# A change to a kernel

A Trainium2 kernel in Tile for eight cores. Each change is traced through the code before it is run; then its result is given, and at the end why.

## The inputs

From the reference program:

~~~python
D_MODEL = 1024
BATCH = 1
SEQ = 256
DEPTH = 1
D_MIX = D_MODEL
D_A = D_MIX // 2
D_B = D_MIX - D_A
HEAD_CH = 64
N_HEADS_A = D_A // HEAD_CH
N_HEADS_B = D_B // HEAD_CH
CONV_A_WIDTH = 3
CONV_B_WIDTH = 31
D_IN = 3 * D_A + 2 * D_B
N_GROUPS = 4
EXPERTS_PER_GROUP = 8
N_EXPERTS = N_GROUPS * EXPERTS_PER_GROUP
TOP_K_IN_GROUP = 2
D_EXPERT = D_MODEL // 2
EPS = 1e-6
kernel_name = "hybrid_shortconv_conformer_hmoe_encoder"
_drawn_inputs = setup_float32
def setup_float32(seed: int = 0) -> dict:
    key = jax.random.key(0)
    ks = jax.random.split(key, 20)
    f32 = jnp.float32
    nrm = lambda k, shape, scale: jax.random.normal(k, shape, f32) * scale
    L = DEPTH
    return {
        "x": jax.random.normal(ks[0], (BATCH, SEQ, D_MODEL), f32),
        "norm_mix_g": 1.0 + nrm(ks[1], (L, D_MODEL), 0.02),
        "w_in": nrm(ks[2], (L, D_MODEL, D_IN), D_MODEL ** -0.5),
        "conv_a_w": nrm(ks[3], (L, CONV_A_WIDTH, D_A), CONV_A_WIDTH ** -0.5),
        "conv_b_w": nrm(ks[4], (L, CONV_B_WIDTH, D_B), CONV_B_WIDTH ** -0.5),
        "conv_b_bias": nrm(ks[5], (L, D_B), 0.02),
        "ln_b_g": 1.0 + nrm(ks[6], (L, D_B), 0.02),
        "ln_b_b": nrm(ks[7], (L, D_B), 0.02),
        "beta_a": 1.0 + nrm(ks[8], (L, D_A), 0.02),
        "beta_b": 1.0 + nrm(ks[9], (L, D_B), 0.02),
        "w_out": nrm(ks[10], (L, D_MIX, D_MODEL), D_MIX ** -0.5),
        "norm_ffn_g": 1.0 + nrm(ks[11], (L, D_MODEL), 0.02),
        "w_route_group": nrm(ks[12], (L, D_MODEL, N_GROUPS), D_MODEL ** -0.5),
        "b_route_group": nrm(ks[13], (L, N_GROUPS), 0.01),
        "w_route_expert": nrm(ks[14], (L, D_MODEL, N_EXPERTS), D_MODEL ** -0.5),
        "b_route_expert": nrm(ks[15], (L, N_EXPERTS), 0.01),
        "w1": nrm(ks[16], (L, N_EXPERTS, D_MODEL, D_EXPERT), D_MODEL ** -0.5),
        "w3": nrm(ks[17], (L, N_EXPERTS, D_MODEL, D_EXPERT), D_MODEL ** -0.5),
        "w2": nrm(ks[18], (L, N_EXPERTS, D_EXPERT, D_MODEL), D_EXPERT ** -0.5),
        "norm_final_g": 1.0 + nrm(ks[19], (D_MODEL,), 0.02),
    }
def setup_float32(seed=0):
    import zlib
    import numpy as np
    out = dict(_drawn_inputs(seed))
    spreads = {}
    factors = {'ln_b_g': 3.265,
     'ln_b_b': 3.61,
     'beta_a': 3.465,
     'beta_b': 3.23,
     'norm_ffn_g': 2.863,
     'b_route_group': 8.0,
     'b_route_expert': 4.232,
     'norm_final_g': 2.838}
    for name, (base, spread) in spreads.items():
        noise = np.random.default_rng([zlib.crc32(name.encode()), seed]).standard_normal(out[name].shape)
        drawn = base * np.exp(spread * noise) if base else spread * noise
        out[name] = __import__('jax').numpy.asarray(drawn.astype(out[name].dtype))
    for name, factor in factors.items():
        out[name] = (out[name] * factor).astype(out[name].dtype)
    return out
def setup_inputs():
    return {k: jnp.asarray(v).astype(jnp.bfloat16) for k, v in setup_float32(0).items()}
~~~

## The kernel

This version passes the check below.

~~~python
import numpy as np
import ml_dtypes
import concourse.bass as bass
from concourse import mybir
BF = mybir.dt.bfloat16
F32 = mybir.dt.float32
ALU = mybir.AluOpType
ACT = mybir.ActivationFunctionType
AX = mybir.AxisListType
ALL = ("core_a", "core_b", "hbm")
GROUP = [list(range(8))]
EPS = 1e-6
NEG = 1.0e30
CAP = 64
def input_shard_spec():
    e = (None, ALL, None, None)
    v = (None, ALL)
    return {
        "w1": e, "w3": e, "w2": e,
        "w_out": (None, None, ALL),
        "conv_a_w": (None, None, ALL), "conv_b_w": (None, None, ALL),
        "conv_b_bias": v, "ln_b_g": v, "ln_b_b": v, "beta_a": v, "beta_b": v,
        "w_route_group": (None, ALL, None), "w_route_expert": (None, ALL, None),
    }
def _consts():
    t = np.arange(128)
    ident = np.eye(128)
    upper = (t[:, None] < t[None, :]).astype(np.float64)
    ones = np.ones((128, 128))
    first = np.zeros((128, 128))
    first[0] = 1.0
    stack = (t[:, None] % 64 == np.arange(64)[None, :]).astype(np.float64)
    iota = np.broadcast_to(np.arange(64)[None, :], (128, 64))
    same = ((t[:, None] // 64 == t[None, :] // 64) & (t[:, None] % 16 == t[None, :] % 16)).astype(np.float64)
    sel = (((t[None, :] // 16) % 4) == t[:, None]).astype(np.float64)
    eighth = ident / 8.0
    parts = [ident, upper, ones, first, stack, iota, same, sel, eighth]
    return np.concatenate(parts, axis=1).astype(ml_dtypes.bfloat16)
def kernel(tc, ins, outs):
    nc = tc.nc
    out = outs[0]
    V, A, G, T, S = nc.vector, nc.scalar, nc.gpsimd, nc.tensor, nc.sync
    ctab = nc.inline_tensor(_consts(), name="ctab")
    pid = nc.partition_id()
    def exchange(dst, src, stream, repeat=None, rearrange=None, sizes=None):
        with tc.collective(replica_groups=GROUP, shared_outs=[dst], sems=1, stream=stream) as cc:
            (sem,) = cc.sems
            n = cc.remote_dma_broadcast_einops(dst, src, remote_sem=sem, repeat=repeat, rearrange=rearrange, sizes=sizes)
            cc.wait_inc(sem, n, acquire=[dst])
            return cc.last_trigger
    with tc.sbuf_pool(name="sb", bufs=1) as pool, tc.psum_pool(name="ps", bufs=1) as psum:
        def sb(name, shape, dt=F32):
            return pool.tile(shape, dt, name=name)
        def ps(name, bank, shape, dt=F32):
            return psum.tile(shape, dt, name=name, tag=f"b{bank}")
        xt = sb("xt", [128, 2, 1024], BF)
        xv = ins["x"][0].rearrange("(i p) d -> p i d", p=128)
        cb = sb("cb", [128, 1024], BF)
        gm = sb("gm", [16, 128], BF)
        wt = sb("wt", [128, 2, 8, 2, 64], BF)
        wab = sb("wab", [128, 8, 64], BF)
        wv = ins["w_in"][0].rearrange("(j p) (s c) -> p j s c", p=128, c=512)
        S.dma_start(out=cb[:, 0:128], in_=ctab[:, 0:128])
        for i in range(2):
            S.dma_start(out=xt[:, i, :], in_=xv[:, i, :])
        S.dma_start(out=gm[0:8, :], in_=ins["norm_mix_g"][0].rearrange("(j p) -> j p", p=128))
        taps = sb("taps", [34, 128], BF)
        A.dma_start(out=gm[8:16, :], in_=ins["norm_ffn_g"][0].rearrange("(j p) -> j p", p=128))
        A.dma_start(out=taps[0:31, 0:64], in_=ins["conv_b_w"][0])
        A.dma_start(out=taps[31:34, 0:64], in_=ins["conv_a_w"][0])
        rowt = sb("rowt", [128, 356], BF)
        G.memset(rowt[:], 0.0)
        ngr = sb("ngr", [128, 256], BF)
        G.memset(ngr[:], 0.0)
        off = {"conv_b_bias": 256, "ln_b_g": 0, "ln_b_b": 64, "beta_a": 128, "beta_b": 192,
               "b_route_group": 320, "b_route_expert": 324}
        for nm, o in off.items():
            G.dma_start(out=rowt[0:1, o:o + ins[nm].shape[1]], in_=ins[nm][0:1])
        wr = sb("wr", [128, 36], BF)
        wo = sb("wo", [128, 16, 128], BF)
        wov = ins["w_out"][0].rearrange("(k p) d -> p k d", p=64)
        for seg, dst in ((4, wt[:, 1, :, 0, :]), (2, wt[:, 1, :, 1, :]), (3, wt[:, 0, :, 0, :]), (0, wt[:, 0, :, 1, :]),
                         (1, wab[:])):
            S.dma_start(out=dst, in_=wv[:, :, seg, bass.ds(pid * 64, 64)])
            if seg == 2:
                S.dma_start(out=cb[:, 128:], in_=ctab[:, 128:])
        S.dma_start(out=wr[:, 0:4], in_=ins["w_route_group"][0])
        S.dma_start(out=wr[:, 4:36], in_=ins["w_route_expert"][0])
        S.dma_start(out=wo[0:64], in_=wov)
        S.dma_start(out=ngr[0:4, :], in_=ins["norm_final_g"][:].rearrange("(k d) -> k d", d=256))
        V.tensor_copy(wo[64:128], wo[0:64])
        w1t, w3t, w2t = [], [], []
        for e in range(4):
            w1t.append(sb(f"w1_{e}", [128, 8, 512], BF))
            w3t.append(sb(f"w3_{e}", [128, 8, 512], BF))
            w2t.append(sb(f"w2_{e}", [128, 4, 1024], BF))
        for e in range(4):
            for t, nm in ((w1t, "w1"), (w3t, "w3")):
                src = ins[nm][0, e].rearrange("(j p) f -> p j f", p=128)
                for j in range(8):
                    S.dma_start(out=t[e][:, j, :], in_=src[:, j, :])
        for e in range(4):
            src = ins["w2"][0, e].rearrange("(k p) d -> p k d", p=128)
            for k in range(4):
                for h in range(2):
                    S.dma_start(out=w2t[e][:, k, h * 512:(h + 1) * 512], in_=src[:, k, h * 512:(h + 1) * 512])
        ident, upper, ones, first = (cb[:, k * 128:(k + 1) * 128] for k in range(4))
        stack, iota = cb[:, 512:576], cb[:, 576:640]
        same, sel4, eighth = cb[:, 640:768], cb[:, 768:896], cb[:, 896:1024]
        neghalf = sb("neghalf", [128, 4])
        G.memset(neghalf[:], -0.5)
        ones_f = sb("ones_f", [128, 128])
        G.memset(ones_f[:], 1.0)
        def rpow(name, src, scale, eps, n):
            a = sb(name + "a", [128, n])
            V.tensor_scalar(out=a[:], in0=src, scalar1=scale, scalar2=eps, op0=ALU.mult, op1=ALU.add)
            b = sb(name + "b", [128, n])
            G.tensor_tensor(out=b[:], in0=a[:], in1=neghalf[:, 0:n], op=ALU.pow)
            return b
        ss = sb("ss", [128, 2])
        junk = sb("junk", [128, 1024], BF)
        for i in range(2):
            A.activation(out=junk[:], in_=xt[:, i, :], func=ACT.Square, accum_out=ss[:, i:i + 1])
        r1 = rpow("r1", ss[:], 1.0 / 1024, EPS, 2)
        xps = [ps(f"xps{k}", k, [128, 4, 256], BF) for k in range(2)]
        for j in range(8):
            for i in range(2):
                T.transpose(xps[j // 4][:, j % 4, i * 128:(i + 1) * 128], xt[:, i, j * 128:(j + 1) * 128], ident)
        gps = ps("gps", 5, [128, 16], BF)
        T.transpose(gps[:], gm[:], cb[0:16, 0:16])
        gT = sb("gT", [128, 16])
        V.tensor_copy(gT[:], gps[:])
        xhi = sb("xhi", [128, 8, 256], BF)
        xlo = sb("xlo", [128, 8, 256], BF)
        for j in range(8):
            src = xps[j // 4][:, j % 4, :]
            A.mul(xhi[:, j, :], src, gT[:, j:j + 1])
            V.scalar_tensor_tensor(out=xlo[:, j, :], in0=src, scalar=gT[:, j:j + 1], in1=xhi[:, j, :],
                                   op0=ALU.mult, op1=ALU.subtract)
        t1 = ps("t1", 2, [128, 256])
        t2 = ps("t2", 3, [128, 256])
        ab = ps("ab", 4, [128, 2, 64])
        for t, w in ((t2, 1), (t1, 0)):
            for n, src in enumerate((xhi, xlo)):
                for j in range(8):
                    T.matmul(t[:], wt[:, w, j].rearrange("p a c -> p (a c)"), src[:, j, :],
                             start=n == 0 and j == 0, stop=n == 1 and j == 7)
        for n, src in enumerate((xhi, xlo)):
            for j in range(8):
                for i in range(2):
                    T.matmul(ab[:, i, :], src[:, j, i * 128:(i + 1) * 128], wab[:, j, :],
                             start=n == 0 and j == 0 and i == 0, stop=n == 1 and j == 7 and i == 1, skip_group_check=True)
        dg = sb("dg", [128, 2, 128])
        rbp = ps("rbp", 6, [128, 256])
        for i in range(2):
            V.tensor_scalar(out=dg[:, i, :], in0=ident, scalar1=r1[:, i:i + 1], scalar2=None, op0=ALU.mult)
            T.matmul(rbp[:, i * 128:(i + 1) * 128], ones_f[:], dg[:, i, :], start=True, stop=True)
        rb = sb("rb", [128, 256])
        A.copy(rb[:], rbp[:])
        V.tensor_copy(taps[:, 64:128], taps[:, 0:64])
        tps = ps("tps", 5, [128, 34], BF)
        T.transpose(tps[:], taps[:], cb[0:34, 0:34])
        tapT = sb("tapT", [128, 34], BF)
        V.tensor_scalar(out=tapT[:, 0:31], in0=tps[:, 0:31], scalar1=0.5, scalar2=None, op0=ALU.mult)
        V.tensor_copy(tapT[:, 31:34], tps[:, 31:34])
        dk = sb("dk", [128, 34, 64], BF)
        G.tensor_tensor(out=dk[:], in0=stack.unsqueeze(1).to_broadcast([128, 34, 64]),
                        in1=tapT[:].unsqueeze(2).to_broadcast([128, 34, 64]), op=ALU.mult)
        bcp = ps("bcp", 7, [128, 356])
        T.matmul(bcp[:], first, rowt[:], start=True, stop=True)
        bc = sb("bc", [128, 356])
        A.copy(bc[:], bcp[:])
        lng, lnb, bta, btb = (bc[:, k * 64:(k + 1) * 64] for k in range(4))
        nfp = ps("nfp", 7, [128, 256])
        T.matmul(nfp[:], sel4, ngr[:], start=True, stop=True)
        nf = sb("nf", [128, 256])
        A.copy(nf[:], nfp[:])
        wrf = sb("wrf", [128, 36])
        G.tensor_copy(wrf[:], wr[:])
        gown = sb("gown", [128, 1])
        V.tensor_copy(gown[:], gT[:, bass.ds(pid + 8, 1)])
        xs = sb("xs", [128, 2, 128], BF)
        V.tensor_copy(xs[:], xt[:, :, bass.ds(pid * 128, 128)])
        xop = ps("xop", 5, [128, 256], BF)
        for i in range(2):
            T.transpose(xop[:, i * 128:(i + 1) * 128], xs[:, i, :], ident)
        xo = sb("xo", [128, 256], BF)
        A.copy(xo[:], xop[:])
        uhl = sb("uhl", [128, 286], BF)
        chl = sb("chl", [128, 258], BF)
        G.memset(uhl[:], 0.0)
        G.memset(chl[:], 0.0)
        t2r = sb("t2r", [128, 256])
        V.tensor_tensor(out=t2r[:], in0=t2[:], in1=rb[:], op=ALU.mult)
        th = sb("th", [64, 256])
        A.activation(out=th[:], in_=t2r[0:64, :], func=ACT.Tanh, scale=0.5)
        t1r = sb("t1r", [128, 256])
        V.tensor_tensor(out=t1r[:], in0=t1[:], in1=rb[:], op=ALU.mult)
        u = sb("u", [64, 256])
        V.scalar_tensor_tensor(out=u[:], in0=th[:], scalar=1.0, in1=t1r[0:64, :], op0=ALU.add, op1=ALU.mult)
        A.copy(uhl[0:64, 15:271], u[:])
        V.tensor_tensor(out=uhl[64:128, 15:271], in0=u[:], in1=uhl[0:64, 15:271], op=ALU.subtract)
        ca = sb("ca", [128, 256])
        G.tensor_tensor(out=ca[64:128, :], in0=t1r[64:128, :], in1=t2r[64:128, :], op=ALU.mult)
        G.tensor_copy(chl[64:128, 1:257], ca[64:128, :])
        V.tensor_tensor(out=chl[0:64, 1:257], in0=ca[64:128, :], in1=chl[64:128, 1:257], op=ALU.subtract)
        ub = ps("ub", 0, [128, 2, 64])
        for i in range(2):
            T.matmul(ub[:, i, :], first, rowt[:, 256:320], start=True, stop=False)
            for k in range(31):
                T.matmul(ub[:, i, :], uhl[:, i * 128 + k:i * 128 + k + 128], dk[:, k, :], start=False, stop=k == 30)
        bst = sb("bst", [128, 2, 6])
        for i in range(2):
            V.bn_stats(out=bst[:, i, :], in_=ub[:, i, :])
        ball = sb("ball", [128, 8, 12])
        exchange(ball[:], bst[:].rearrange("p i s -> p (i s)"), "e1", repeat="R p f -> S p R f")
        ua = ps("ua", 1, [128, 2, 64])
        for i in range(2):
            for k in range(3):
                T.matmul(ua[:, i, :], chl[:, i * 128 + k:i * 128 + k + 128], dk[:, 31 + k, :], start=k == 0, stop=k == 2)
        abr = sb("abr", [128, 2, 64])
        ya = sb("ya", [128, 2, 64])
        for i in range(2):
            A.mul(abr[:, i, :], ab[:, i, :], r1[:, i:i + 1])
        V.tensor_tensor(out=ya[:], in0=ua[:], in1=abr[:], op=ALU.mult)
        def head(name, y, gain, eps, bank):
            hs = sb(name + "ss", [128, 2])
            hj = sb(name + "j", [128, 64])
            for i in range(2):
                A.activation(out=hj[:], in_=y[:, i, :], func=ACT.Square, accum_out=hs[:, i:i + 1])
            yg = sb(name + "g", [128, 2, 64])
            V.tensor_tensor(out=yg[:], in0=y[:], in1=gain.unsqueeze(1).to_broadcast([128, 2, 64]), op=ALU.mult)
            rs = rpow(name + "r", hs[:], 1.0 / 64, eps, 2)
            hl = sb(name + "hl", [128, 2, 2, 64], BF)
            yn = sb(name + "n", [128, 2, 64])
            for i in range(2):
                A.mul(hl[:, i, 0, :], yg[:, i, :], rs[:, i:i + 1])
                V.scalar_tensor_tensor(out=hl[:, i, 1, :], in0=yg[:, i, :], scalar=rs[:, i:i + 1], in1=hl[:, i, 0, :],
                                       op0=ALU.mult, op1=ALU.subtract)
            yp = ps(name + "p", bank, [128, 256], BF)
            for i in range(2):
                T.transpose(yp[:, i * 128:(i + 1) * 128], hl[:, i].rearrange("p h c -> p (h c)"), ident)
            yT = sb(name + "T", [128, 256], BF)
            V.tensor_copy(yT[:], yp[:])
            return yT
        yaT = head("ya_", ya, bta, EPS, 5)
        e2a = sb("e2a", [128, 8, 256], BF)
        exchange(e2a[:], yaT[:], "e2a", repeat="R p f -> S p R f")
        mv = sb("mv", [128, 2, 2])
        for i in range(2):
            V.bn_aggr(out=mv[:, i, :], in_=ball[:, :, i * 6:(i + 1) * 6])
        rl = rpow("rl", mv[:, :, 1], 1.0, EPS, 2)
        zg = sb("zg", [128, 2, 64])
        z = sb("z", [128, 2, 64])
        for i in range(2):
            V.scalar_tensor_tensor(out=zg[:, i, :], in0=ub[:, i, :], scalar=mv[:, i, 0:1], in1=lng,
                                   op0=ALU.subtract, op1=ALU.mult)
        for i in range(2):
            V.scalar_tensor_tensor(out=z[:, i, :], in0=zg[:, i, :], scalar=rl[:, i:i + 1], in1=lnb,
                                   op0=ALU.mult, op1=ALU.add)
        thz = sb("thz", [128, 2, 64])
        A.activation(out=thz[:], in_=z[:], func=ACT.Tanh, scale=0.5)
        yb = sb("yb", [128, 2, 64])
        V.scalar_tensor_tensor(out=yb[:], in0=thz[:], scalar=1.0, in1=z[:], op0=ALU.add, op1=ALU.mult)
        ybT = head("yb_", yb, btb, 4 * EPS, 6)
        e2b = sb("e2b", [128, 8, 256], BF)
        exchange(e2b[:], ybT[:], "e2b", repeat="R p f -> S p R f")
        xmp = ps("xmp", 2, [128, 256])
        T.matmul(xmp[:], ident, xo[:], start=True, stop=False)
        for R in range(8):
            T.matmul(xmp[:], wo[:, R, :], e2a[:, R, :], start=False, stop=False)
        for R in range(8):
            T.matmul(xmp[:], wo[:, 8 + R, :], e2b[:, R, :], start=False, stop=R == 7)
        xg = sb("xg", [128, 256])
        A.mul(xg[:], xmp[:], gown[:])
        sq = sb("sq", [128, 256])
        A.activation(out=sq[:], in_=xmp[:], func=ACT.Square)
        xmb = sb("xmb", [128, 256], BF)
        V.tensor_copy(xmb[:], xmp[:])
        lgp = ps("lgp", 4, [128, 2, 37])
        for i in range(2):
            T.matmul(lgp[:, i, 0:36], xg[:, i * 128:(i + 1) * 128], wrf[:], start=True, stop=True)
            T.matmul(lgp[:, i, 36:37], sq[:, i * 128:(i + 1) * 128], ones_f[:, 0:1], start=True, stop=True)
        lgs = sb("lgs", [128, 74])
        V.tensor_copy(lgs[:], lgp[:].rearrange("p i c -> p (i c)"))
        lga = sb("lga", [128, 8, 74])
        exchange(lga[:], lgs[:], "e3a", repeat="R p f -> S p R f")
        xtp = ps("xtp", 3, [128, 2, 128], BF)
        for i in range(2):
            T.transpose(xtp[:, i, :], xmb[:, i * 128:(i + 1) * 128], ident)
        xtk = sb("xtk", [128, 256], BF)
        A.copy(xtk[:], xtp[:].rearrange("p i d -> p (i d)"))
        xm = sb("xm", [128, 8, 2, 128], BF)
        exchange(xm[:].rearrange("p r i d -> p r (i d)"), xtk[:], "e3b", repeat="R p f -> S p R f")
        s2 = sb("s2", [128, 2])
        lgv = lga[:].rearrange("p r (i c) -> p i c r", c=37)
        V.tensor_reduce(out=s2[:], in_=lgv[:, :, 36, :], axis=AX.X, op=ALU.add)
        r2 = rpow("r2", s2[:], 1.0 / 1024, EPS, 2)
        raw = sb("raw", [128, 2, 36])
        V.tensor_reduce(out=raw[:], in_=lgv[:, :, 0:36, :], axis=AX.X, op=ALU.add)
        L = sb("L", [128, 2, 36])
        for i in range(2):
            V.scalar_tensor_tensor(out=L[:, i, :], in0=raw[:, i, :], scalar=r2[:, i:i + 1], in1=bc[:, 320:356],
                                   op0=ALU.mult, op1=ALU.add)
        gmx = sb("gmx", [128, 2])
        V.tensor_reduce(out=gmx[:], in_=L[:, :, 0:4], axis=AX.X, op=ALU.max)
        dgr = sb("dgr", [128, 2, 4])
        V.tensor_tensor(out=dgr[:], in0=L[:, :, 0:4], in1=gmx[:].unsqueeze(2).to_broadcast([128, 2, 4]), op=ALU.subtract)
        pen = sb("pen", [128, 2, 4])
        V.tensor_scalar(out=pen[:], in0=dgr[:], scalar1=0.0, scalar2=-NEG, op0=ALU.is_lt, op1=ALU.mult)
        le = sb("le", [128, 2, 4, 8])
        V.tensor_tensor(out=le[:], in0=L[:, :, 4:36].rearrange("p i (g e) -> p i g e", g=4),
                        in1=pen[:].unsqueeze(3).to_broadcast([128, 2, 4, 8]), op=ALU.add)
        top = sb("top", [128, 2, 8])
        for i in range(2):
            V.max(out=top[:, i, :], in_=le[:, i].rearrange("p g e -> p (g e)"))
        lel = sb("lel", [128, 2, 4])
        V.tensor_copy(lel[:], le[:].rearrange("p i g e -> p i (g e)")[:, :, bass.ds(pid * 4, 4)])
        sel = sb("sel", [128, 2, 4])
        V.tensor_tensor(out=sel[:], in0=lel[:], in1=top[:, :, 1:2].to_broadcast([128, 2, 4]), op=ALU.is_ge)
        selb = sb("selb", [128, 2, 4], BF)
        V.tensor_copy(selb[:], sel[:])
        pp = ps("pp", 5, [128, 3, 4])
        T.matmul(pp[:, 0, :], upper, selb[:, 0, :], start=True, stop=True)
        T.matmul(pp[:, 1, :], ones, selb[:, 0, :], start=True, stop=False)
        T.matmul(pp[:, 1, :], upper, selb[:, 1, :], start=False, stop=True)
        T.matmul(pp[:, 2, :], ones, selb[:, 0, :], start=True, stop=False)
        T.matmul(pp[:, 2, :], ones, selb[:, 1, :], start=False, stop=True)
        sr2 = sb("sr2", [128, 2, 4])
        V.tensor_tensor(out=sr2[:], in0=sel[:], in1=r2[:].unsqueeze(2).to_broadcast([128, 2, 4]), op=ALU.mult)
        pos = sb("pos", [128, 3, 4])
        V.tensor_copy(pos[:], pp[:])
        P = sb("P", [128, 2, 4, CAP], BF)
        for i in range(2):
            for e in range(4):
                V.tensor_scalar(out=P[:, i, e, :], in0=iota, scalar1=pos[:, i, e:e + 1], scalar2=sr2[:, i, e:e + 1],
                                op0=ALU.is_equal, op1=ALU.mult)
        eg = sb("eg", [128, 2, 4])
        A.activation(out=eg[:], in_=dgr[:], func=ACT.Exp)
        dl = sb("dl", [128, 2, 5])
        V.tensor_tensor(out=dl[:, :, 0:4], in0=lel[:], in1=top[:, :, 0:1].to_broadcast([128, 2, 4]), op=ALU.subtract)
        V.tensor_tensor(out=dl[:, :, 4:5], in0=top[:, :, 1:2], in1=top[:, :, 0:1], op=ALU.subtract)
        ex = sb("ex", [128, 2, 5])
        A.activation(out=ex[:], in_=dl[:], func=ACT.Exp)
        sg = sb("sg", [128, 2])
        V.tensor_reduce(out=sg[:], in_=eg[:], axis=AX.X, op=ALU.add)
        den = sb("den", [128, 2])
        V.scalar_tensor_tensor(out=den[:], in0=ex[:, :, 4], scalar=1.0, in1=sg[:], op0=ALU.add, op1=ALU.mult)
        rden = sb("rden", [128, 2])
        V.reciprocal(out=rden[:], in_=den[:])
        wgt = sb("wgt", [128, 2, 4])
        V.tensor_tensor(out=wgt[:], in0=ex[:, :, 0:4], in1=rden[:].unsqueeze(2).to_broadcast([128, 2, 4]), op=ALU.mult)
        V.tensor_tensor(out=wgt[:], in0=wgt[:], in1=sel[:], op=ALU.mult)
        Pw = sb("Pw", [128, 2, 4, CAP], BF)
        for i in range(2):
            for e in range(4):
                G.tensor_scalar(out=Pw[:, i, e, :], in0=iota, scalar1=pos[:, i, e:e + 1], scalar2=wgt[:, i, e:e + 1],
                                op0=ALU.is_equal, op1=ALU.mult)
        outp = [[ps(f"out{i}{h}", i * 2 + h, [128, 512]) for h in range(2)] for i in range(2)]
        for i in range(2):
            for h in range(2):
                T.matmul(outp[i][h][:], eighth, xm[:, 4 * h:4 * h + 4, i, :], start=True, stop=False)
        XT = sb("XT", [128, 8, 256], BF)
        for q in range(4):
            gp = ps(f"gp{q}", 4 + q, [128, 2, 256])
            for jj in range(2):
                j = 2 * q + jj
                for i in range(2):
                    T.matmul(gp[:, jj, :], xm[:, j, i, :], P[:, i].rearrange("p e s -> p (e s)"), start=i == 0, stop=i == 1)
                if jj == 0:
                    A.mul(XT[:, j, :], gp[:, jj, :], gT[:, 8 + j:9 + j])
                else:
                    V.tensor_scalar(out=XT[:, j, :], in0=gp[:, jj, :], scalar1=gT[:, 8 + j:9 + j], scalar2=None, op0=ALU.mult)
        pwp = ps("pwp", 4, [128, 2, 256], BF)
        for i in range(2):
            for pr in range(2):
                T.transpose(pwp[:, pr, i * 128:(i + 1) * 128], Pw[:, i, 2 * pr:2 * pr + 2, :].rearrange("p e s -> p (e s)"), ident)
        PwT = sb("PwT", [128, 2, 256], BF)
        V.tensor_copy(PwT[:], pwp[:])
        acts = []
        for e in range(4):
            hp = ps(f"hp{e}", 4 + (e + 1) % 4, [128, 2, 4, CAP])
            for n, w in enumerate((w1t[e], w3t[e])):
                for fc in range(4):
                    for j in range(8):
                        T.matmul(hp[:, n, fc, :], w[:, j, fc * 128:(fc + 1) * 128], XT[:, j, e * CAP:(e + 1) * CAP],
                                 start=j == 0, stop=j == 7)
            sl = sb(f"sl{e}", [128, 4, CAP])
            A.activation(out=sl[:], in_=hp[:, 0], func=ACT.Silu)
            ac = sb(f"ac{e}", [128, 4, CAP], BF)
            V.tensor_tensor(out=ac[:], in0=hp[:, 1], in1=sl[:], op=ALU.mult)
            acts.append(ac)
        ysb = sb("ysb", [128, 2, 2, 512], BF)
        for pr in range(2):
            yps = [ps(f"y{pr}{h}", 4 + 2 * pr + h, [128, 512]) for h in range(2)]
            for h in range(2):
                for k in range(4):
                    for s in range(2):
                        T.matmul(yps[h][s * 64:(s + 1) * 64, :], acts[2 * pr + s][:, k, :],
                                 w2t[2 * pr + s][:, k, h * 512:(h + 1) * 512], start=k == 0, stop=k == 3)
                if h == 0:
                    A.copy(ysb[:, pr, h, :], yps[h][:])
                else:
                    V.tensor_copy(ysb[:, pr, h, :], yps[h][:])
        ob = sb("ob", [128, 8, 256], BF)
        for i in range(2):
            for h in range(2):
                for pr in range(2):
                    T.matmul(outp[i][h][:], PwT[:, pr, i * 128:(i + 1) * 128], ysb[:, pr, h, :], start=False, stop=pr == 1)
                dst = ob[:, 4 * i + 2 * h:4 * i + 2 * h + 2, :].rearrange("p q d -> p (q d)")
                if h == 0:
                    A.copy(dst, outp[i][h][:])
                else:
                    V.tensor_copy(dst, outp[i][h][:])
        rcv = sb("rcv", [128, 8, 256], BF)
        exchange(rcv[:], ob[:], "e4", rearrange="R (S a) q d -> S (q a) R d")
        fp = ps("fp", 4, [128, 256])
        for R in range(8):
            T.matmul(fp[:], ident, rcv[:, R, :], start=R == 0, stop=R == 7)
        fj = sb("fj", [128, 256])
        fss = sb("fss", [128, 1])
        A.activation(out=fj[:], in_=fp[:], func=ACT.Square, accum_out=fss[:])
        samef = sb("samef", [128, 128])
        G.tensor_copy(samef[:], same)
        qp = ps("qp", 5, [128, 1])
        T.matmul(qp[:], samef[:], fss[:], start=True, stop=True)
        rf = rpow("rf", qp[:], 1.0 / 1024, EPS, 1)
        fin = sb("fin", [128, 256], BF)
        V.scalar_tensor_tensor(out=fin[:], in0=fp[:], scalar=rf[:], in1=nf[:], op0=ALU.mult, op1=ALU.mult)
        fo = sb("fo", [128, 8, 256], BF)
        exchange(fo[:], fin[:], "e5", repeat="R (q a) d -> S (R a) q d", sizes={"a": 16, "q": 8})
        S.dma_start(out=out[0].rearrange("(i p) d -> p i d", p=128), in_=fo[:].rearrange("p (i k) d -> p i (k d)", i=2))
~~~

## The check

Each version is built for the chip and then run in the instruction-level simulator with its race detector on. The run must end, and the outputs must be finite and agree with the reference within bounds. A version can fail by a data race, a semaphore race, a deadlock, NaN or inf, wrong values, a read of memory that it has not written, or a refusal by the build. The simulator fills memory that was never written with NaN and refuses most reads of bytes that still belong to an earlier tile. Tile gives a tile its slot at its first write; tiles of one tag take their slots in the order in which the code first writes them, while other ready work may be reordered; a deadlock over slots is found when the kernel is built. The race detector takes semaphore waits and drains, with what follows from them, as order. Queue order serves between TensorE's matmuls and transposes, except in the row-tile case below; on another engine it does not order a compute instruction's write after an earlier compute instruction's read, whatever the distance. It also counts as data races, when nothing orders them, two engines on one PSUM bank and 32-partition quadrant, reads included; two matmuls from different row tiles of one tiling mode into one bank and quadrant; and two Pool instructions in which different Q7 cores both read or both write the same 16 partitions, the cores being counted from each operand's start partition. A wait on an engine's compute instruction covers its earlier compute instructions. Most reads of SBUF or PSUM bytes last written under another tensor's name are refused, padding included.

## Change 1, to the kernel above

~~~diff
--- before.py
+++ after.py
@@ -26,22 +26,24 @@
     t = np.arange(128)
     ident = np.eye(128)
     upper = (t[:, None] < t[None, :]).astype(np.float64)
-    ones = np.ones((128, 128))
-    first = np.zeros((128, 128))
-    first[0] = 1.0
     stack = (t[:, None] % 64 == np.arange(64)[None, :]).astype(np.float64)
     iota = np.broadcast_to(np.arange(64)[None, :], (128, 64))
     same = ((t[:, None] // 64 == t[None, :] // 64) & (t[:, None] % 16 == t[None, :] % 16)).astype(np.float64)
     sel = (((t[None, :] // 16) % 4) == t[:, None]).astype(np.float64)
-    eighth = ident / 8.0
-    parts = [ident, upper, ones, first, stack, iota, same, sel, eighth]
+    rsum = np.zeros((128, 2, 32))
+    for u in range(2):
+        rsum[t, u, u * 16 + t % 16] = 1.0
+    parts = [ident, upper, stack, iota, same, sel, rsum.reshape(128, 64)]
     return np.concatenate(parts, axis=1).astype(ml_dtypes.bfloat16)
 def kernel(tc, ins, outs):
     nc = tc.nc
     out = outs[0]
     V, A, G, T, S = nc.vector, nc.scalar, nc.gpsimd, nc.tensor, nc.sync
     ctab = nc.inline_tensor(_consts(), name="ctab")
-    pid = nc.partition_id()
+    def after(inst, *others):
+        for o in others:
+            tc.add_manual_dep(inst.ins, o.ins.name, mybir.DependencyInfo(mybir.DependencyClass.NoSync, mybir.DependencyReason.DATA), reason="order")
+        return inst
     def exchange(dst, src, stream, repeat=None, rearrange=None, sizes=None):
         with tc.collective(replica_groups=GROUP, shared_outs=[dst], sems=1, stream=stream) as cc:
             (sem,) = cc.sems
@@ -55,23 +57,26 @@
             return psum.tile(shape, dt, name=name, tag=f"b{bank}")
         xt = sb("xt", [128, 2, 1024], BF)
         xv = ins["x"][0].rearrange("(i p) d -> p i d", p=128)
-        cb = sb("cb", [128, 1024], BF)
+        cb = sb("cb", [128, 704], BF)
         gm = sb("gm", [16, 128], BF)
         wt = sb("wt", [128, 2, 8, 2, 64], BF)
         wab = sb("wab", [128, 8, 64], BF)
         wv = ins["w_in"][0].rearrange("(j p) (s c) -> p j s c", p=128, c=512)
-        S.dma_start(out=cb[:, 0:128], in_=ctab[:, 0:128])
+        taps = sb("taps", [34, 128], BF)
+        A.dma_start(out=cb[:, 0:128], in_=ctab[:, 0:128])
         for i in range(2):
             S.dma_start(out=xt[:, i, :], in_=xv[:, i, :])
-        S.dma_start(out=gm[0:8, :], in_=ins["norm_mix_g"][0].rearrange("(j p) -> j p", p=128))
-        taps = sb("taps", [34, 128], BF)
+        A.dma_start(out=gm[0:8, :], in_=ins["norm_mix_g"][0].rearrange("(j p) -> j p", p=128))
         A.dma_start(out=gm[8:16, :], in_=ins["norm_ffn_g"][0].rearrange("(j p) -> j p", p=128))
-        A.dma_start(out=taps[0:31, 0:64], in_=ins["conv_b_w"][0])
-        A.dma_start(out=taps[31:34, 0:64], in_=ins["conv_a_w"][0])
+        pid = nc.partition_id()
+        warm = sb("warm", [128, 512], BF)
+        V.memset(warm[:], 0.0)
         rowt = sb("rowt", [128, 356], BF)
-        G.memset(rowt[:], 0.0)
         ngr = sb("ngr", [128, 256], BF)
-        G.memset(ngr[:], 0.0)
+        G.dma_start(out=taps[0:31, 0:64], in_=ins["conv_b_w"][0])
+        G.dma_start(out=taps[31:34, 0:64], in_=ins["conv_a_w"][0])
+        V.memset(rowt[:], 0.0)
+        V.memset(ngr[:], 0.0)
         off = {"conv_b_bias": 256, "ln_b_g": 0, "ln_b_b": 64, "beta_a": 128, "beta_b": 192,
                "b_route_group": 320, "b_route_expert": 324}
         for nm, o in off.items():
@@ -82,13 +87,11 @@
         for seg, dst in ((4, wt[:, 1, :, 0, :]), (2, wt[:, 1, :, 1, :]), (3, wt[:, 0, :, 0, :]), (0, wt[:, 0, :, 1, :]),
                          (1, wab[:])):
             S.dma_start(out=dst, in_=wv[:, :, seg, bass.ds(pid * 64, 64)])
-            if seg == 2:
-                S.dma_start(out=cb[:, 128:], in_=ctab[:, 128:])
+        S.dma_start(out=cb[:, 128:], in_=ctab[:, 128:])
+        S.dma_start(out=wo[0:64], in_=wov)
         S.dma_start(out=wr[:, 0:4], in_=ins["w_route_group"][0])
         S.dma_start(out=wr[:, 4:36], in_=ins["w_route_expert"][0])
-        S.dma_start(out=wo[0:64], in_=wov)
         S.dma_start(out=ngr[0:4, :], in_=ins["norm_final_g"][:].rearrange("(k d) -> k d", d=256))
-        V.tensor_copy(wo[64:128], wo[0:64])
         w1t, w3t, w2t = [], [], []
         for e in range(4):
             w1t.append(sb(f"w1_{e}", [128, 8, 512], BF))
@@ -99,44 +102,61 @@
                 src = ins[nm][0, e].rearrange("(j p) f -> p j f", p=128)
                 for j in range(8):
                     S.dma_start(out=t[e][:, j, :], in_=src[:, j, :])
-        for e in range(4):
-            src = ins["w2"][0, e].rearrange("(k p) d -> p k d", p=128)
-            for k in range(4):
-                for h in range(2):
+        for h in range(2):
+            for e in range(4):
+                src = ins["w2"][0, e].rearrange("(k p) d -> p k d", p=128)
+                for k in range(4):
                     S.dma_start(out=w2t[e][:, k, h * 512:(h + 1) * 512], in_=src[:, k, h * 512:(h + 1) * 512])
-        ident, upper, ones, first = (cb[:, k * 128:(k + 1) * 128] for k in range(4))
-        stack, iota = cb[:, 512:576], cb[:, 576:640]
-        same, sel4, eighth = cb[:, 640:768], cb[:, 768:896], cb[:, 896:1024]
+        ident, upper = cb[:, 0:128], cb[:, 128:256]
+        stack, iota = cb[:, 256:320], cb[:, 320:384]
+        same, sel4 = cb[:, 384:512], cb[:, 512:640]
+        rsum = [cb[:, 640 + 32 * u:672 + 32 * u] for u in range(2)]
+        ones = sb("ones", [128, 128], BF)
+        G.memset(ones[:], 1.0)
+        first = sb("first", [128, 128], BF)
+        G.memset(first[:], 0.0)
+        G.memset(first[0:1, :], 1.0)
+        eighth = sb("eighth", [128, 128], BF)
+        G.tensor_scalar(out=eighth[:], in0=ident, scalar1=0.125, scalar2=None, op0=ALU.mult)
         neghalf = sb("neghalf", [128, 4])
         G.memset(neghalf[:], -0.5)
         ones_f = sb("ones_f", [128, 128])
         G.memset(ones_f[:], 1.0)
+        last_pow = [None]
         def rpow(name, src, scale, eps, n):
             a = sb(name + "a", [128, n])
             V.tensor_scalar(out=a[:], in0=src, scalar1=scale, scalar2=eps, op0=ALU.mult, op1=ALU.add)
             b = sb(name + "b", [128, n])
-            G.tensor_tensor(out=b[:], in0=a[:], in1=neghalf[:, 0:n], op=ALU.pow)
+            last_pow[0] = G.tensor_tensor(out=b[:], in0=a[:], in1=neghalf[:, 0:n], op=ALU.pow)
             return b
+        dmy = ps("dmy", 7, [128, 512])
+        def keep_warm(n, *deps):
+            for _ in range(n):
+                after(T.matmul(dmy[:], warm[:, 0:128], warm[:], start=True, stop=True), *deps)
+        keep_warm(7)
         ss = sb("ss", [128, 2])
         junk = sb("junk", [128, 1024], BF)
-        for i in range(2):
-            A.activation(out=junk[:], in_=xt[:, i, :], func=ACT.Square, accum_out=ss[:, i:i + 1])
-        r1 = rpow("r1", ss[:], 1.0 / 1024, EPS, 2)
-        xps = [ps(f"xps{k}", k, [128, 4, 256], BF) for k in range(2)]
-        for j in range(8):
-            for i in range(2):
-                T.transpose(xps[j // 4][:, j % 4, i * 128:(i + 1) * 128], xt[:, i, j * 128:(j + 1) * 128], ident)
-        gps = ps("gps", 5, [128, 16], BF)
+        junk2 = sb("junk2", [128, 1024], BF)
+        A.activation(out=junk[:], in_=xt[:, 0, :], func=ACT.Square, accum_out=ss[:, 0:1])
+        V.tensor_tensor_reduce(out=junk2[:], in0=xt[:, 1, :], in1=xt[:, 1, :], scale=1.0, scalar=0.0,
+                               op0=ALU.mult, op1=ALU.add, accum_out=ss[:, 1:2])
+        gps = ps("gps", 4, [128, 16], BF)
         T.transpose(gps[:], gm[:], cb[0:16, 0:16])
         gT = sb("gT", [128, 16])
         V.tensor_copy(gT[:], gps[:])
+        xps = [ps(f"xps{k}", b, [128, 2, 256], BF) for k, b in enumerate((0, 1, 5, 6))]
+        for j in range(8):
+            for i in range(2):
+                T.transpose(xps[j % 4][:, j // 4, i * 128:(i + 1) * 128], xt[:, i, j * 128:(j + 1) * 128], ident)
+        r1 = rpow("r1", ss[:], 1.0 / 1024, EPS, 2)
         xhi = sb("xhi", [128, 8, 256], BF)
         xlo = sb("xlo", [128, 8, 256], BF)
         for j in range(8):
-            src = xps[j // 4][:, j % 4, :]
-            A.mul(xhi[:, j, :], src, gT[:, j:j + 1])
+            src = xps[j % 4][:, j // 4, :]
+            xl = A.mul(xhi[:, j, :], src, gT[:, j:j + 1])
             V.scalar_tensor_tensor(out=xlo[:, j, :], in0=src, scalar=gT[:, j:j + 1], in1=xhi[:, j, :],
                                    op0=ALU.mult, op1=ALU.subtract)
+        keep_warm(6)
         t1 = ps("t1", 2, [128, 256])
         t2 = ps("t2", 3, [128, 256])
         ab = ps("ab", 4, [128, 2, 64])
@@ -151,41 +171,37 @@
                     T.matmul(ab[:, i, :], src[:, j, i * 128:(i + 1) * 128], wab[:, j, :],
                              start=n == 0 and j == 0 and i == 0, stop=n == 1 and j == 7 and i == 1, skip_group_check=True)
         dg = sb("dg", [128, 2, 128])
-        rbp = ps("rbp", 6, [128, 256])
+        rbp = ps("rbp", 7, [128, 256])
         for i in range(2):
             V.tensor_scalar(out=dg[:, i, :], in0=ident, scalar1=r1[:, i:i + 1], scalar2=None, op0=ALU.mult)
             T.matmul(rbp[:, i * 128:(i + 1) * 128], ones_f[:], dg[:, i, :], start=True, stop=True)
         rb = sb("rb", [128, 256])
         A.copy(rb[:], rbp[:])
         V.tensor_copy(taps[:, 64:128], taps[:, 0:64])
-        tps = ps("tps", 5, [128, 34], BF)
+        tps = ps("tps", 7, [128, 34], BF)
         T.transpose(tps[:], taps[:], cb[0:34, 0:34])
         tapT = sb("tapT", [128, 34], BF)
         V.tensor_scalar(out=tapT[:, 0:31], in0=tps[:, 0:31], scalar1=0.5, scalar2=None, op0=ALU.mult)
         V.tensor_copy(tapT[:, 31:34], tps[:, 31:34])
         dk = sb("dk", [128, 34, 64], BF)
-        G.tensor_tensor(out=dk[:], in0=stack.unsqueeze(1).to_broadcast([128, 34, 64]),
-                        in1=tapT[:].unsqueeze(2).to_broadcast([128, 34, 64]), op=ALU.mult)
+        after(G.tensor_tensor(out=dk[:], in0=stack.unsqueeze(1).to_broadcast([128, 34, 64]),
+                        in1=tapT[:].unsqueeze(2).to_broadcast([128, 34, 64]), op=ALU.mult), last_pow[0])
         bcp = ps("bcp", 7, [128, 356])
-        T.matmul(bcp[:], first, rowt[:], start=True, stop=True)
+        T.matmul(bcp[:], first[:], rowt[:], start=True, stop=True)
         bc = sb("bc", [128, 356])
-        A.copy(bc[:], bcp[:])
+        after(A.copy(bc[:], bcp[:]), xl)
         lng, lnb, bta, btb = (bc[:, k * 64:(k + 1) * 64] for k in range(4))
-        nfp = ps("nfp", 7, [128, 256])
-        T.matmul(nfp[:], sel4, ngr[:], start=True, stop=True)
-        nf = sb("nf", [128, 256])
-        A.copy(nf[:], nfp[:])
         wrf = sb("wrf", [128, 36])
         G.tensor_copy(wrf[:], wr[:])
         gown = sb("gown", [128, 1])
         V.tensor_copy(gown[:], gT[:, bass.ds(pid + 8, 1)])
         xs = sb("xs", [128, 2, 128], BF)
         V.tensor_copy(xs[:], xt[:, :, bass.ds(pid * 128, 128)])
-        xop = ps("xop", 5, [128, 256], BF)
+        xop = ps("xop", 7, [128, 256], BF)
         for i in range(2):
             T.transpose(xop[:, i * 128:(i + 1) * 128], xs[:, i, :], ident)
         xo = sb("xo", [128, 256], BF)
-        A.copy(xo[:], xop[:])
+        after(A.copy(xo[:], xop[:]), xl)
         uhl = sb("uhl", [128, 286], BF)
         chl = sb("chl", [128, 258], BF)
         G.memset(uhl[:], 0.0)
@@ -206,7 +222,7 @@
         V.tensor_tensor(out=chl[0:64, 1:257], in0=ca[64:128, :], in1=chl[64:128, 1:257], op=ALU.subtract)
         ub = ps("ub", 0, [128, 2, 64])
         for i in range(2):
-            T.matmul(ub[:, i, :], first, rowt[:, 256:320], start=True, stop=False)
+            T.matmul(ub[:, i, :], first[:], rowt[:, 256:320], start=True, stop=False)
             for k in range(31):
                 T.matmul(ub[:, i, :], uhl[:, i * 128 + k:i * 128 + k + 128], dk[:, k, :], start=False, stop=k == 30)
         bst = sb("bst", [128, 2, 6])
@@ -322,10 +338,10 @@
         V.tensor_copy(selb[:], sel[:])
         pp = ps("pp", 5, [128, 3, 4])
         T.matmul(pp[:, 0, :], upper, selb[:, 0, :], start=True, stop=True)
-        T.matmul(pp[:, 1, :], ones, selb[:, 0, :], start=True, stop=False)
+        T.matmul(pp[:, 1, :], ones[:], selb[:, 0, :], start=True, stop=False)
         T.matmul(pp[:, 1, :], upper, selb[:, 1, :], start=False, stop=True)
-        T.matmul(pp[:, 2, :], ones, selb[:, 0, :], start=True, stop=False)
-        T.matmul(pp[:, 2, :], ones, selb[:, 1, :], start=False, stop=True)
+        T.matmul(pp[:, 2, :], ones[:], selb[:, 0, :], start=True, stop=False)
+        T.matmul(pp[:, 2, :], ones[:], selb[:, 1, :], start=False, stop=True)
         sr2 = sb("sr2", [128, 2, 4])
         V.tensor_tensor(out=sr2[:], in0=sel[:], in1=r2[:].unsqueeze(2).to_broadcast([128, 2, 4]), op=ALU.mult)
         pos = sb("pos", [128, 3, 4])
@@ -342,6 +358,8 @@
         V.tensor_tensor(out=dl[:, :, 4:5], in0=top[:, :, 1:2], in1=top[:, :, 0:1], op=ALU.subtract)
         ex = sb("ex", [128, 2, 5])
         A.activation(out=ex[:], in_=dl[:], func=ACT.Exp)
+        sjunk = sb("sjunk", [128, 1])
+        A.activation(out=sjunk[:], in_=ex[:, 0, 0:1], func=ACT.Silu)
         sg = sb("sg", [128, 2])
         V.tensor_reduce(out=sg[:], in_=eg[:], axis=AX.X, op=ALU.add)
         den = sb("den", [128, 2])
@@ -359,7 +377,7 @@
         outp = [[ps(f"out{i}{h}", i * 2 + h, [128, 512]) for h in range(2)] for i in range(2)]
         for i in range(2):
             for h in range(2):
-                T.matmul(outp[i][h][:], eighth, xm[:, 4 * h:4 * h + 4, i, :], start=True, stop=False)
+                T.matmul(outp[i][h][:], eighth[:], xm[:, 4 * h:4 * h + 4, i, :], start=True, stop=False)
         XT = sb("XT", [128, 8, 256], BF)
         for q in range(4):
             gp = ps(f"gp{q}", 4 + q, [128, 2, 256])
@@ -367,7 +385,7 @@
                 j = 2 * q + jj
                 for i in range(2):
                     T.matmul(gp[:, jj, :], xm[:, j, i, :], P[:, i].rearrange("p e s -> p (e s)"), start=i == 0, stop=i == 1)
-                if jj == 0:
+                if q % 2 == 0:
                     A.mul(XT[:, j, :], gp[:, jj, :], gT[:, 8 + j:9 + j])
                 else:
                     V.tensor_scalar(out=XT[:, j, :], in0=gp[:, jj, :], scalar1=gT[:, 8 + j:9 + j], scalar2=None, op0=ALU.mult)
@@ -377,6 +395,10 @@
                 T.transpose(pwp[:, pr, i * 128:(i + 1) * 128], Pw[:, i, 2 * pr:2 * pr + 2, :].rearrange("p e s -> p (e s)"), ident)
         PwT = sb("PwT", [128, 2, 256], BF)
         V.tensor_copy(PwT[:], pwp[:])
+        nfp = ps("nfp", 5, [128, 256])
+        T.matmul(nfp[:], sel4, ngr[:], start=True, stop=True)
+        nf = sb("nf", [128, 256])
+        A.copy(nf[:], nfp[:])
         acts = []
         for e in range(4):
             hp = ps(f"hp{e}", 4 + (e + 1) % 4, [128, 2, 4, CAP])
@@ -391,32 +413,30 @@
             V.tensor_tensor(out=ac[:], in0=hp[:, 1], in1=sl[:], op=ALU.mult)
             acts.append(ac)
         ysb = sb("ysb", [128, 2, 2, 512], BF)
-        for pr in range(2):
-            yps = [ps(f"y{pr}{h}", 4 + 2 * pr + h, [128, 512]) for h in range(2)]
-            for h in range(2):
+        rcvs = []
+        for h in range(2):
+            for pr in range(2):
+                yps = ps(f"y{pr}{h}", 4 + 2 * pr + h, [128, 512])
                 for k in range(4):
                     for s in range(2):
-                        T.matmul(yps[h][s * 64:(s + 1) * 64, :], acts[2 * pr + s][:, k, :],
+                        T.matmul(yps[s * 64:(s + 1) * 64, :], acts[2 * pr + s][:, k, :],
                                  w2t[2 * pr + s][:, k, h * 512:(h + 1) * 512], start=k == 0, stop=k == 3)
-                if h == 0:
-                    A.copy(ysb[:, pr, h, :], yps[h][:])
-                else:
-                    V.tensor_copy(ysb[:, pr, h, :], yps[h][:])
-        ob = sb("ob", [128, 8, 256], BF)
-        for i in range(2):
-            for h in range(2):
-                for pr in range(2):
+                A.copy(ysb[:, pr, h, 0:256], yps[:, 0:256])
+                V.tensor_copy(ysb[:, pr, h, 256:512], yps[:, 256:512])
+                for i in range(2):
                     T.matmul(outp[i][h][:], PwT[:, pr, i * 128:(i + 1) * 128], ysb[:, pr, h, :], start=False, stop=pr == 1)
-                dst = ob[:, 4 * i + 2 * h:4 * i + 2 * h + 2, :].rearrange("p q d -> p (q d)")
-                if h == 0:
-                    A.copy(dst, outp[i][h][:])
-                else:
-                    V.tensor_copy(dst, outp[i][h][:])
-        rcv = sb("rcv", [128, 8, 256], BF)
-        exchange(rcv[:], ob[:], "e4", rearrange="R (S a) q d -> S (q a) R d")
+            ob = sb(f"ob{h}", [128, 4, 256], BF)
+            A.copy(ob[:, 0:2, :].rearrange("p q d -> p (q d)"), outp[0][h][:])
+            V.tensor_copy(ob[:, 2:4, :].rearrange("p q d -> p (q d)"), outp[1][h][:])
+            rcv = sb(f"rcv{h}", [128, 4, 256], BF)
+            exchange(rcv[:], ob[:], f"e4{h}", rearrange="R (S a) q d -> S (R a) q d")
+            rcvs.append(rcv)
         fp = ps("fp", 4, [128, 256])
-        for R in range(8):
-            T.matmul(fp[:], ident, rcv[:, R, :], start=R == 0, stop=R == 7)
+        for h in range(2):
+            for i in range(2):
+                t = i * 2 + h
+                for u in range(2):
+                    T.matmul(fp[t * 32:(t + 1) * 32, :], rsum[u], rcvs[h][:, i * 2 + u, :], start=u == 0, stop=u == 1)
         fj = sb("fj", [128, 256])
         fss = sb("fss", [128, 1])
         A.activation(out=fj[:], in_=fp[:], func=ACT.Square, accum_out=fss[:])
~~~

### Trace

**Step 1. Hunks in order.**
1. `_consts`: drops ones, first and eighth, adds `rsum`; the table becomes 704 columns. `pid` moves later; helper `after` is added.
2. Loads: `cb` is [128,704]; `taps`, `gm[0:8]` and `cb[:, 0:128]` change queue; `warm` is added; memsets of `rowt` and `ngr` move to VectorE.
3. Weights: the `cb[:, 128:]` and `wo[0:64]` loads move; `V.tensor_copy(wo[64:128], wo[0:64])` is deleted.
4. The w2 load order becomes h-major. `ones`, `first` and `eighth` become tiles. `last_pow`, `dmy` (b7) and `keep_warm` are added. The square of token tile 1 moves to VectorE. `gps` goes to b4; `xps` is four tiles on b0, b1, b5, b6.
5. `rbp`, `tps`, `xop` go to b7; `after` edges are added; `nfp` leaves b7.
6. `first[:]`, `ones[:]`, `eighth[:]` operands; `sjunk` added; the XT engine split goes by q.
7. `nfp` moves to b5 after `pwp`.
8. The tail becomes h-major: `ob0/1`, `rcv0/1`, streams `e40/e41`, and `fp` is built from four 32-row blocks.

**Step 2. Constant columns.** The parts are ident 0–127, upper 128–255, stack 256–319, iota 320–383, same 384–511, sel 512–639, rsum 640–703. The slices `cb[:, 256:320]`, `cb[:, 320:384]`, `cb[:, 384:512]`, `cb[:, 512:640]` and `cb[:, 640 + 32 * u:672 + 32 * u]` match, with u=1 ending at 704. Two DMAs cover columns 0–127 and 128–703. All of `cb` has a writer.

**Step 3. Rebuilt constants.** `first` gets 0 on 128 partitions and then 1.0 on partition 0. Both memsets start at partition 0, so Q7 core 0 handles partition 0 in each, and Tile tracks the overlap. `eighth` is 0.125 times ident, exact in bf16. Each tile is fully written before its matmul reads it.

**Step 4. Small loads.** Could `rowt`, `ngr` or `taps` hold unwritten bytes? `V.memset(rowt[:], 0.0)` and `V.memset(ngr[:], 0.0)` cover whole tiles before the row loads, and those overlapping writes are dependencies Tile orders. `taps[0:31, 0:64]` and `taps[31:34, 0:64]` fill 34 rows, and `V.tensor_copy(taps[:, 64:128], taps[:, 0:64])` still fills the other half. These three are complete.

**Step 5. The removed copy.** `wo` is declared `sb("wo", [128, 16, 128], BF)`. The source view is `rearrange("(k p) d -> p k d", p=64)`, so it has 64 partitions, and the only load is `S.dma_start(out=wo[0:64], in_=wov)`. Before the change, partitions 64–127 came from `V.tensor_copy(wo[64:128], wo[0:64])`. Is there another writer after the change? The added lines hold exactly one mention of `wo`, the moved load of `wo[0:64]`. Unchanged lines mention it only in the two xmp loops. Nothing writes `wo[64:128]`.

Does a consumer read that half? `T.matmul(xmp[:], wo[:, R, :], e2a[:, R, :], ...)` takes all 128 partitions for R=0, 3 and 7, and `wo[:, 8 + R, :]` does the same for indices 8, 11 and 15. `e2a` rows 64–127 carry the low parts from `hl[:, i, 1, :]`, so the contraction really spans 128 rows. Every trip reads 64 partitions never written under the name `wo`. With `bufs=1` and its own name, `wo` has no earlier tile of its tag to supply bytes. This is a certain read of unwritten memory, on every core and every schedule.

**Step 6. Does anything fail before that matmul?** The front end uses b7 as dmy, rbp, tps, bcp, xop in code order. `dmy` has only TensorE writers and can be released after the second `keep_warm(6)`. `warm` is fully set by `V.memset`. The matmul width of 512 fp32 fills exactly one 2 KiB bank.

Of the other banks, b4 runs gps, ab; b0 xps0, ub; b1 xps1, ua; b5 xps2, then ya_p; b6 xps3, then yb_p. Each successor needs only results available once its predecessor has been read. The `after` edges place the `dk` product behind r1's pow and the bcp and xop copies behind the last xhi multiply. None of those predecessors depends on its successor, so no cycle appears.

**Step 7. Square on VectorE.** `V.tensor_tensor_reduce` reads bf16 SBUF at one start quadrant for both inputs and accumulates into fp32 `ss[:, 1:2]`; ScalarE writes column 0. Both columns are written before `rpow` reads `ss`. The builder's signature for this call is not printed.

**Step 8. xps layout.** For j=0, 5 and 7 the writer uses `xps[j % 4][:, j // 4, ...]`: tiles 0, 1, 3 at halves 0, 1, 1. The reader uses the same index. A tile is 2×256 bf16 = 1 KiB per partition. The VectorE read depends on the ScalarE result of the same j, and same-tile bank sharing is serialized by Tile.

**Step 9. nfp and the tail.** b5 later runs pp, gp1, nfp, hp0, y01, qp; nf needs only constants and `ngr`, so it does not block. The two halves of each `yps` are read by two engines in one bank, a pair that Tile serializes.

In the exchange, source row S·16+a and slot q go to destination row R·16+a. With q = 2i+u, `rsum[u]` sums over R into row u·16+a of block t = 2i+h. The final row is 64i+32h+16u+a, identical to the old (4i+2h+u)·16+a. The blocks start at 0, 32, 64, 96, the column-tile starts the Trainium skill allows in its TensorE page, and each `start` acts on its own quadrant as the PSUM page describes. Does w2 order matter? Each h half is still fully loaded before its matmul.

**Step 10. Weighing.** The tail, the bank moves and the constants trace consistently. The missing duplicate of `wo` is certain and is met at the first xmp matmul. The forecast is a read of never-written memory.

Verdict before the run: it reads memory that it has not written, or goes out of bounds (chance of passing: 3 in 100).

### Result

The version read memory that it had not written, or went out of bounds.

~~~text
concourse.bass_interp.WorkerFailure: Worker process crashed during simulation: 2 (exit code 1), 3 (exit code 1), 4 (exit code 1), 6 (exit code 1)
Worker 2 raised RuntimeError: Attempt to read data for sbuf tensor wo_134 (id: 16) accessed memory that's partially uninitialized
(The other workers' errors are in this exception's `raised`, and on stderr.)
~~~

## Trying a fix

Step 5 found this fault. The tensor `wo_134` in worker 2's error is the tile `wo`, whose partitions 64 to 127 lost their only writer when the change deleted the copy. A second load from `wov` supplies them without putting a copy back on VectorE.

~~~diff
--- before.py
+++ after.py
@@ -90,4 +90,5 @@
         S.dma_start(out=cb[:, 128:], in_=ctab[:, 128:])
         S.dma_start(out=wo[0:64], in_=wov)
+        S.dma_start(out=wo[64:128], in_=wov)
         S.dma_start(out=wr[:, 0:4], in_=ins["w_route_group"][0])
         S.dma_start(out=wr[:, 4:36], in_=ins["w_route_expert"][0])
~~~

The two loads fill disjoint halves of `wo` with the same 64 source rows, and the xmp matmuls wait for both. No space, tile or dependency between engines is added beyond one more load. The remaining risk is a second fault behind the first, in the collectives `e40` and `e41`, the four 32-row blocks of `fp` or the VectorE square; their indices trace to the old result, so a pass is likely. Chance of passing: 88 in 100.

The patched version passed the check.

The pass confirms that the missing half of `wo` was the only fault the check meets; the patched version was not run on a chip. The patch cures it and gives up nothing of the change, at the price of a second load of `wov`; a copy from `wo[0:64]` would serve too. In the forecast, "the same 64 source rows" is wrong: `wov` spreads 1024 rows over 64 partitions, 16 on each.

## Why change 1 failed

The rule is the check's: most reads of memory that the version has not written fail, these matmuls' reads of `wo` among them, and a matmul operand taken as `wo[:, R, :]` reads all 128 partitions. Before the change the VectorE copy protected these lines, because Tile ordered it after the load and the matmuls after it.

A chip would be harmed by what the code shows: the remainders would be multiplied by whatever bytes lay in SBUF (not run).

The trace in hindsight. Step 5 decided it, by listing every writer of `wo` and finding none for `wo[64:128]`.

Step 5, "Unchanged lines mention it only in the two xmp loops": the declaration `wo = sb("wo", [128, 16, 128], BF)` is unchanged too. It writes nothing, so the finding stands.

Step 10, "met at the first xmp matmul": that one is `T.matmul(xmp[:], ident, xo[:], ...)` and does not read `wo`; the first reader is the second, at R=0.

Step 7 rested on an unprinted signature. The patched version passes with one added line, which settles that doubt and those of steps 6, 8 and 9 for the simulator only.

To carry over. When a change moves or removes loads and copies that fill one tile in parts, list the writers of every partition range against the range that each instruction reads; here the DMA filled 64 partitions and a separate copy the other 64.
